# A change to a kernel

A Trainium2 kernel in raw Bass. Each change is traced through the code before it is run; then its result is given, and at the end why.

## The inputs

From the reference program:

~~~python
D_MODEL = 1024
BATCH = 1
SEQ = 256
DEPTH = 2
N_HEADS = 8
QK_NOPE_DIM = 64
QK_ROPE_DIM = 32
V_HEAD_DIM = 64
Q_LORA_RANK = 384
KV_LORA_RANK = 256
ROPE_THETA = 10000.0
Q_BLOCK = 128
CONV_CHANNELS = 512
CONV_WIDTH = 31
POOL_WINDOWS = (2, 4, 8, 16)
POOL_GROUPS = 4
POOL_CHANNELS = 512
POOL_GROUP_DIM = POOL_CHANNELS // POOL_GROUPS
N_BRANCHES = 3
D_FF = -(-8 * D_MODEL // (3 * 256)) * 256
EPS = 1e-6
IN_WIDTHS = (Q_LORA_RANK, KV_LORA_RANK, QK_ROPE_DIM, 2 * CONV_CHANNELS, POOL_CHANNELS, N_BRANCHES * D_MODEL)
D_IN = sum(IN_WIDTHS)
kernel_name = "hybrid_mla_conformer_pool_gated_block"
_drawn_inputs = setup_inputs
def setup_inputs(seed: int = 0) -> dict:
    key = jax.random.key(seed)
    ks = jax.random.split(key, 32)
    L, D = DEPTH, D_MODEL
    def dense(k, shape, fan_in):
        return jax.random.normal(k, shape, jnp.float32) * fan_in ** -0.5
    def gain(k, shape):
        return 1.0 + 0.02 * jax.random.normal(k, shape, jnp.float32)
    x = jax.random.normal(ks[0], (BATCH, SEQ, D), jnp.float32)
    offsets = jax.random.randint(ks[1], (BATCH, 1), 0, 4096, dtype=jnp.int32)
    positions = offsets + jnp.arange(SEQ, dtype=jnp.int32)[None, :]
    return {
        "x": x,
        "positions": positions,
        "mix_norm_pre": gain(ks[2], (L, D)),
        "w_in": dense(ks[3], (L, D, D_IN), D),
        "q_norm": gain(ks[4], (L, Q_LORA_RANK)),
        "w_uq": dense(ks[5], (L, Q_LORA_RANK, N_HEADS * (QK_NOPE_DIM + QK_ROPE_DIM)), Q_LORA_RANK),
        "kv_norm": gain(ks[6], (L, KV_LORA_RANK)),
        "w_uk": dense(ks[7], (L, KV_LORA_RANK, N_HEADS * QK_NOPE_DIM), KV_LORA_RANK),
        "w_uv": dense(ks[8], (L, KV_LORA_RANK, N_HEADS * V_HEAD_DIM), KV_LORA_RANK),
        "w_attn_o": dense(ks[9], (L, N_HEADS * V_HEAD_DIM, D), N_HEADS * V_HEAD_DIM),
        "conv_w": dense(ks[10], (L, CONV_WIDTH, CONV_CHANNELS), CONV_WIDTH),
        "conv_b": 0.02 * jax.random.normal(ks[11], (L, CONV_CHANNELS), jnp.float32),
        "conv_ln_g": gain(ks[12], (L, CONV_CHANNELS)),
        "conv_ln_b": 0.02 * jax.random.normal(ks[13], (L, CONV_CHANNELS), jnp.float32),
        "w_conv_o": dense(ks[14], (L, CONV_CHANNELS, D), CONV_CHANNELS),
        "pool_w": dense(ks[15], (L, POOL_GROUPS, POOL_GROUP_DIM, POOL_GROUP_DIM), POOL_GROUP_DIM),
        "pool_scale": 1.0 + 0.1 * jax.random.normal(ks[16], (L, POOL_CHANNELS), jnp.float32),
        "w_pool_o": dense(ks[17], (L, POOL_CHANNELS, D), POOL_CHANNELS),
        "w_mix_o": dense(ks[18], (L, D, D), D),
        "mix_norm_post": gain(ks[19], (L, D)),
        "ffn_norm_pre": gain(ks[20], (L, D)),
        "w_gate": dense(ks[21], (L, D, D_FF), D),
        "w_up": dense(ks[22], (L, D, D_FF), D),
        "w_down": dense(ks[23], (L, D_FF, D), D_FF),
        "ffn_norm_post": gain(ks[24], (L, D)),
    }
def setup_inputs(seed=0):
    import zlib
    import numpy as np
    out = dict(_drawn_inputs(seed))
    spreads = {}
    factors = {'q_norm': 8.0,
     'kv_norm': 8.0,
     'conv_ln_g': 12.088,
     'conv_ln_b': 21.094,
     'ffn_norm_post': 3.576,
     'pool_scale': 3.719}
    for name, (base, spread) in spreads.items():
        noise = np.random.default_rng([zlib.crc32(name.encode()), seed]).standard_normal(out[name].shape)
        drawn = base * np.exp(spread * noise) if base else spread * noise
        out[name] = __import__('jax').numpy.asarray(drawn.astype(out[name].dtype))
    for name, factor in factors.items():
        out[name] = (out[name] * factor).astype(out[name].dtype)
    return out
~~~

## The kernel

This version passes the check below. Parts that the changes do not touch are left out, as marked.

~~~python
from contextlib import ExitStack
import concourse.bass as bass
import numpy as np
from concourse import mybir
F32 = mybir.dt.float32
F32R = mybir.dt.float32r
I32 = mybir.dt.int32
ALU = mybir.AluOpType
ACT = mybir.ActivationFunctionType
AX_X = mybir.AxisListType.X
P = 128
LAYERS, SEQ, D = 2, 256, 1024
TOK = SEQ // P
# ... lines 14 to 17 left out
Q_RANK, KV_RANK = 384, 256
CONV, TAPS = 512, 31
CT = CONV // P
POOL_WINDOWS = (2, 4, 8, 16)
D_FF = 2816
FT = D_FF // P
# ... lines 24 to 31 left out
(U_G, U_A, U_CQ, U_CKV, U_Q, U_POOL, U_K, U_V, U_GATE, U_POOLO, U_ATTNO, U_CONVO, U_MIX, U_FFN,
# ... lines 33 to 37 left out
BLK = 32
QUADS = P // BLK
HEAD_MOVES = QUADS * (QK // BLK)
# ... lines 41 to 46 left out
PAIR = (("G", "CQ", "Q", "K", "GATE0", "GATE2", "GATE4", "POOLO", "ATTNO", "CONVO", "MIX",
         "F0", "F1", "F2", "F3", "F4", "FL", "DOWN"),
        ("A", "CKV", "POOL", "V", "GATE1", "GATE3", "GATE5", "POOLO", "ATTNO", "CONVO", "MIX",
# ... lines 50 to 52 left out
LAST_UNIT = (
    {"G": 3, "CQ": 11, "Q": 18, "K": 23, "GATE0": 28, "GATE2": 36, "GATE4": 44, "POOLO": 50, "ATTNO": 54,
     "CONVO": 58, "MIX": 68, "F0": 72, "F1": 80, "F2": 88, "F3": 96, "F4": 104, "FL": 112, "DOWN": 134},
    {"A": 7, "CKV": 15, "POOL": 22, "V": 24, "GATE1": 32, "GATE3": 40, "GATE5": 48, "POOLO": 52, "ATTNO": 56,
     "CONVO": 60, "F0": 76, "F1": 84, "F2": 92, "F3": 100, "F4": 108})
FULL = (len(PAIR[0]), len(PAIR[1]) - len(WIDE))
FREED = tuple(len(uses) - len(WIDE) for uses in PAIR)
def freed(pair, use):
    before = PAIR[pair][:PAIR[pair].index(use)]
    return len([u for u in before if u not in WIDE])
# ... lines 63 to 69 stand in the diff
T_USES = len(TP)
HI_OF = [n for n in TP if n[:2] != "HC" and n[0] not in "PV"]
MUL_OF = [n for n in TP if n[0] in "XF"]
TP_FULL = T_USES // 2
# ... lines 74 to 77 left out
STAT_WIDTH = [D, D, Q_RANK, Q_RANK, KV_RANK, KV_RANK, D, D, D, D, D, D]
# ... lines 79 to 81 left out
H_CQ, H_CKV, H_O, H_POOL, H_CONV = 0, 3, 5, 9, 13
STEPS = HEADS // 2 * TOK
TAP_ORDER = [(c, k) for k in range(TAPS) for c in range(CT)]
# ... lines 85 to 91 left out
def unit_scales(u):
    if U_Q <= u < U_POOL:
        return [(0, HEADS * QK, C_QN + u - U_Q)]
# ... lines 95 to 100 left out
def build(nc, W, pool_w, par_d, const_d, gain_d, x_d, xc_d, pos_d, out_d):
    with ExitStack() as ctx:
        def sb(name, shape, dt=F32):
            return ctx.enter_context(nc.sbuf_tensor(name, shape, dt))
        def sem(name):
            return ctx.enter_context(nc.semaphore(name))
# ... lines 107 to 113 left out
        hT_hi = sb("hT_hi", [P, FT, SEQ], F32R)
        hT_lo = sb("hT_lo", [P, FT, SEQ], F32R)
        gain = sb("gain", [P, D])
        const = sb("const", [P, NCONST])
# ... lines 118 to 120 left out
        hcT = sb("hcT", [P, CT, TAPS - 1 + SEQ])
        cacc = sb("cacc", [P, CT, SEQ])
        gates = sb("gates", [P, TOK, 3 * D])
# ... lines 124 to 148 left out
        pooled = sg[:, :, :].rearrange("p t n -> p (t n)").rearrange("p (g n) -> p g n", g=4)
        u_sb, hc = u_hc[:, 0], u_hc[:, 1]
        q_t = gates[:, :, 2 * D:3 * D].rearrange("p t (h s) -> p t h s", h=HEADS)
        k_t = u_hc[:, :, :, :].rearrange("p b c (t h j) -> p (b c) t h j", t=TOK, h=HEADS)
# ... lines 153 to 158 stand in the diff
        hid = u_sb
        x_cols = gates[:, :, 2 * D - KD:3 * D]
        turned, placed = (gates[:, i, 0:D].rearrange("p (q t k j) -> p q t k j", q=QUADS, t=TOK, k=4)
                          for i in range(2))
        cq = gates[:, :, D:D + Q_RANK + CKV_W]
# ... lines 164 to 168 left out
        tp = ctx.enter_context(nc.psum_tensor("tp", [P, 2, 512], F32))
# ... lines 170 to 174 left out
        hi_done = sem("hi_done")
# ... lines 176 to 181 left out
        tp_free = [sem(f"tp_free{b}") for b in range(2)]
# ... lines 183 to 186 left out
        const_in = sem("const_in")
# ... lines 188 to 212 left out
        half_sq = sem("half_sq")
        half_mean = sem("half_mean")
        pad_zero = sem("pad_zero")
        rope_step = sem("rope_step")
# ... lines 217 to 222 stand in the diff
        q_stored = sem("q_stored")
        k_in = [sem(f"k_in{i}") for i in range(2)]
        conv_dve = sem("conv_dve")
        csum_done = sem("csum_done")
# ... lines 227 to 236 left out
        s_done = sem("s_done")
        max_done = sem("max_done")
        exp_done = sem("exp_done")
        inv_done = sem("inv_done")
# ... lines 241 to 246 stand in the diff
        def split3(ap, a):
            return ap.rearrange("p (a b) -> p a b", a=a)
        def f(ap):
            return ap.bitcast(F32)
# ... lines 251 to 260 left out
        def acc_freed(eng, l, b, use):
            eng.wait_ge(free[b], l * FREED[b // 2] + freed(b // 2, use) + 1)
        def tp_filled(eng, l, n):
            eng.wait_ge(tp_full[n % 2], l * TP_FULL + n // 2 + 1 - TP_GIVEN)
        def tp_emptied(eng, l, n):
            eng.wait_ge(tp_free[n % 2], l * (T_USES // 2) + n // 2 + 1)
        def hid_tiles(j):
            return slice(4 * j, min(4 * j + 4, FT))
        def placed_for(j, t):
            k = hid_tiles(j)
            return placed[:, :, t, 0:k.stop - k.start, :].rearrange("p q k j -> p k q j")
        def hid_part(dst, j, t):
            return dst[:, hid_tiles(j), tokens(t)].rearrange("p k (q j) -> p k q j", q=QUADS)
        def move_keys(eng, l, part):
            for h in range(2):
                eng.wait_ge(misc_full[h], l * 2 + 1)
            for i in range(HEAD_MOVES // 2 * part, HEAD_MOVES // 2 * (part + 1)):
                c, q = divmod(i, QUADS)
# ... lines 279 to 284 stand in the diff
            eng.wait_ge(misc_free[b], l * M_USES + use + 1)
        def stat_ready(eng, l, n):
            eng.wait_ge(r_done, l * NSTAT + n + 1)
        def given_x(name):
# ... lines 289 to 293 left out
        def _(sp):
            def load_columns(t):
                edges = (0 if t == 0 else KD, KD + 512, KD + D)
                for h in range(2):
                    c = slice(edges[h], edges[h + 1])
                    sp.dma_start(x_cols[:, t, c], xc_d[t * P:(t + 1) * P, c]).then_inc(xc_in[t][h], 16)
            load_columns(0)
            def load(l, u, width):
                g = l * UNITS + u
                if g >= RING:
                    lo_ready(sp, g - RING)
                sp.dma_start(raw[:, g % RING, 0:width], W[g * P:(g + 1) * P, 0:width]
                             ).then_inc(raw_in[g % RING], 16)
            def load_gain(l, n):
                if l or n:
                    sp.wait_ge(yg_done, l * 8 + n * 4)
                sp.dma_start(gain[:, :], gain_d[l * 2 + n:l * 2 + n + 1, :].to_broadcast((P, D))
                             ).then_inc(gain_in, 16)
            def load_pool_weights(l):
                if l:
                    tp_filled(sp, l - 1, TPN["MT1"])
                sp.dma_start(pw_sb[:, :], pool_w[l * P:(l + 1) * P, :]).then_inc(pw_in, 16)
            def place(l, j, q):
                sp.wait_ge(turn_done, TOK * (l * CHUNKS + j + 1))
                if l or j:
                    sp.wait_ge(hid_lo, TOK * (l * CHUNKS + j))
                width = (hid_tiles(j).stop - 4 * j) * BLK
                for c in range(QUADS):
                    src, dst = (gates[BLK * at:BLK * (at + 1), i, D // QUADS * to:D // QUADS * (to + 1)]
# ... lines 323 to 328 stand in the diff
                    for j in range(CHUNKS):
                        q = u - (U_FFN + 8 * j + 17 if j < FULL_CHUNKS else U_DOWN + 13)
                        if 0 <= q < QUADS:
                            place(l, j, q)
                    if l == 0 and u == U_G + 3:
                        load_columns(1)
                    if l == 0 and u == U_G + 4:
                        for t in range(TOK):
                            sp.dma_start(x[:, t, :], x_d[t * P:(t + 1) * P, :]).then_inc(x_in[t], 16)
                    if u == U_POOL:
# ... lines 339 to 344 stand in the diff
                        load_gain(l, 1)
            for t in range(TOK):
                for h in range(2):
                    sp.wait_ge(x_ready[t], 4 * (LAYERS - 1) + 3 + h)
                    k = slice(512 * h, 512 * (h + 1))
                    sp.dma_start(out_d[t * P:(t + 1) * P, k], x[:, t, k]).then_inc(stored, 16)
            sp.wait_ge(stored, 16 * 2 * TOK)
        @block.tensor
        def _(pe):
# ... lines 354 to 357 left out
            XT, HT = (xT_hi, xT_lo), (hT_hi, hT_lo)
            def tok_mm(g, t, kts, width, banks, srcT, first, last):
                s_hi, s_lo = srcT
                s = g % RING
                for i, kt in enumerate(kts):
                    for j, b in enumerate(banks):
                        c = (i * len(banks) + j) * width
                        mm = mm3(b, s_hi[:, kt, tokens(t)], s_lo[:, kt, tokens(t)],
# ... lines 366 to 370 left out
            for l in range(LAYERS):
# ... lines 372 to 382 left out
                def tp_wait(n):
                    if l * (T_USES // 2) + n // 2:
                        pe.wait_ge(tp_free[n % 2], l * (T_USES // 2) + n // 2)
# ... lines 386 to 388 left out
                def col_group(u0, n, per, width, pair, use, srcT, kt0=0, beside=None, after=None, mid=None, begun=0):
                    for i in range(begun, n):
                        if beside:
                            beside(i)
                        unit_ready(u0 + i)
                        for t in range(TOK):
                            b = 2 * pair + t
                            if i == 0:
                                bank_free(b, use)
                            if t == 1 and i == n - 1 and mid:
                                mid()
                            kts = [kt0 + i * per + k for k in range(per)]
                            mm = tok_mm(base + u0 + i, t, kts, width, [acc[:, b, 0:width]], srcT,
                                        kt0, kt0 + n * per - 1)
                            if t == 1:
                                mm.then_inc(unit_used, 1)
                            elif i == n - 1:
                                mm.then_inc(full[pair], 1)
                        if after:
                            after(i)
                def transposes(n, blocks):
                    b = n % 2
                    tp_wait(n)
                    for i, (src, rows) in enumerate(blocks):
                        mm = pe.transpose(tp[0:rows, b, i * P:(i + 1) * P], src, ident)
                    mm.then_inc(tp_full[b], 1)
                def x_transposes(l, name, t):
                    for h in range(2):
# ... lines 417 to 419 left out
                        if n // 2:
                            pe.wait_ge(tp_free[b], n // 2)
# ... lines 422 to 490 left out
                def last_halves(u0, n, tail):
                    for h in range(2):
                        for i in range(n - tail, n):
                            s = (base + u0 + i) % RING
                            c = slice(512 * h, 512 * (h + 1))
                            mm = mm3(acc[:, 2 + h, :], hT_hi[:, i, tokens(1)], hT_lo[:, i, tokens(1)],
# ... lines 497 to 501 left out
                def wide_group(u0, n, use, srcT, waits, ahead=None):
# ... lines 503 to 512 left out
                    for first, last in [(0, 2)] + [(i, i + 1) for i in range(2, n - 5)] + [(n - 5, n)]:
                        order = (1, 0) if use == "DOWN" and first == 0 else (0, 1)
                        for t in order:
# ... lines 516 to 520 left out
                            for i in range(first, last):
                                waits(i, t)
                                if t == order[0]:
                                    unit_ready(u0 + i)
                                elif i == n - 2 and ahead:
                                    ahead()
# ... lines 527 to 542 stand in the diff
                col_group(U_CKV, 4, 2, CKV_W, 1, "CKV", XT, beside=cq_transposes)
                for i in range(3):
                    unit_ready(U_Q + i)
                    for t in range(TOK):
                        if i == 0:
                            tp_emptied(pe, l, TPN["CQ0"] + t)
                            bank_free(t, "Q")
                            misc_wait(t, M_Q)
                        mm = tok_mm(base + U_Q + i, t, [i], 384, [acc[:, t, 0:384], misc[:, t, 0:384]], HT, 0, 2)
# ... lines 552 to 555 left out
                for t in range(TOK):
                    acc_freed(pe, l, 2 + t, "CKV")
                    transposes(TPN["CKV0"] + t, [(cq[:, t, c * P:(c + 1) * P], P) for c in range(3, 5)])
                col_group(U_POOL, 4, 2, 512, 1, "POOL", XT)
                for t in range(TOK):
                    tp_emptied(pe, l, TPN["CKV0"] + t)
                col_group(U_K, 1, 2, 512, 0, "K", HT, kt0=H_CKV)
                for t in range(TOK):
                    acc_freed(pe, l, 2 + t, "POOL")
# ... lines 565 to 577 left out
                col_group(U_V, 1, 2, 512, 1, "V", HT, kt0=H_CKV)
                def pool_products():
                    pe.wait_ge(pw_in, 16 * (l + 1))
                    for h in range(2):
                        misc_emptied(pe, l, h, M_D)
                        n = TPN["MT0"] + h
                        tp_wait(n)
                        for g in range(2 * h, 2 * h + 2):
                            mm = pe.matmul(tp[:, n % 2, (g % 2) * SEQ:(g % 2 + 1) * SEQ],
                                           pw_sb[:, g * P:(g + 1) * P], pooled[:, g, :], start=True, stop=True)
                        mm.then_inc(tp_full[n % 2], 1)
                def scores(n):
                    hp, t = n // 2, n % 2
                    keys = (t + 1) * P
                    if n == 0:
                        pe.wait_ge(q_stored, QUADS * (l + 1))
# ... lines 594 to 605 left out
                def p_transposes(n):
                    t = n % 2
                    pe.wait_ge(exp_done, l * STEPS + (n + 1))
                    transposes(TPN[f"P{n}"], [(probs[:, n % 2, i, k * P:(k + 1) * P], P)
                                              for i in range(2) for k in range(t + 1)])
                def weighted_values(n):
# ... lines 612 to 614 left out
                    tp_wait(TPN[f"V{n}"])
# ... lines 616 to 687 left out
                wide_group(U_MIX, KD, "MIX", XT, mix_waits, lambda: x_transposes(l, "F", 0))
# ... lines 689 to 700 left out
        def _(act):
            act.dma_start(raw[:, 0, :], W[0:P, :]).then_inc(first_in, 16)
            act.preload_act_table(ACT.Sigmoid)
            for l in range(LAYERS):
                base = l * UNITS
                def hi(u):
# ... lines 707 to 711 left out
                    for first, end, col in unit_scales(u) or [(0, width, None)]:
                        by = 1.0 if col is None else par[:, l, col:col + 1]
                        ins = act.activation(w_hi[:, s, first:end], raw[:, s, first:end], ACT.Copy, scale=by)
                    ins.then_inc(hi_done, 1)
                def his(first, last):
                    for u in range(first, last):
                        hi(u)
# ... lines 719 to 729 left out
                def hi_scaled(name, dst):
                    act.wait_ge(mul_done, l * len(MUL_OF) + MUL_OF.index(name) + 1)
                    w = dst.shape[1] * dst.shape[2]
                    src = given_x(name) if l == 0 and name[0] == "X" else tp[:, TPN[name] % 2, 0:w]
                    act.activation(dst, split3(src, dst.shape[1]), ACT.Copy).then_inc(tp_hi, 1)
                def hi_T(name, dst, by=1.0):
                    n = TPN[name]
                    tp_filled(act, l, n)
                    w = dst.shape[1] * dst.shape[2]
                    act.activation(dst, split3(tp[0:dst.shape[0], n % 2, 0:w], dst.shape[1]), ACT.Copy, scale=by
# ... lines 740 to 743 left out
                def x_square(n, t, count):
                    act.wait_ge(x_ready[t], count)
                    square(n, x[:, t, :])
                def entry(u0, name, n, post, at, r_post, count):
                    wide_square(at, r_post, 0, post)
                    his(u0, u0 + 3)
                    for h in range(2):
                        hi_scaled(f"{name}{h}", xT_hi[:, 4 * h:4 * h + 4, tokens(0)])
                    his(u0 + 3, u0 + 4)
                    wide_square(at, r_post + 1, 1, post)
                    his(u0 + 4, u0 + 5)
                    x_square(n, 0, count)
                    for h in range(2):
                        hi_scaled(f"{name}{2 + h}", xT_hi[:, 4 * h:4 * h + 4, tokens(1)])
                    x_square(n + 1, 1, count)
                if l == 0:
                    def hi_first(h):
                        c = slice(512 * h, 512 * (h + 1))
                        act.wait_ge(first_in, 16)
                        act.activation(w_hi[:, 0, c], raw[:, 0, c], ACT.Copy).then_inc((first_hi, hi_done)[h], 1)
                    hi_first(0)
                    hi_scaled("X0", xT_hi[:, 0:4, tokens(0)])
                    hi_first(1)
                    his(1, 2)
                    hi_scaled("X1", xT_hi[:, 4:8, tokens(0)])
                    his(2, 4)
                    for h in range(2):
                        hi_scaled(f"X{2 + h}", xT_hi[:, 4 * h:4 * h + 4, tokens(1)])
                    his(4, 5)
# ... lines 773 to 776 left out
                    entry(U_G, "X", R_X, "DOWN", l - 1, R_DOWN, l * 4)
                his(5, 6)
                bank(0, "G")
                act.activation(sg[:, 0, :], acc[:, 0, :], ACT.Sigmoid, scale=stat(R_X)).then_inc(free[0], 1)
                his(6, 8)
# ... lines 782 to 800 stand in the diff
                for t in range(TOK):
                    acc_freed(act, l, t, "CQ")
                    square(R_CQ + t, cq[:, t, 0:Q_RANK])
                for t in range(TOK):
                    hi_T(f"CQ{t}", hT_hi[:, H_CQ:H_CQ + 3, tokens(t)])
                his(17, 20)
                for t in range(TOK):
                    bank(2 + t, "CKV")
                    act.activation(cq[:, t, Q_RANK:Q_RANK + CKV_W], acc[:, 2 + t, 0:CKV_W], ACT.Copy,
                                   scale=rstd(l, R_X + t)).then_inc(free[2 + t], 1)
                his(20, 22)
                for t in range(TOK):
                    acc_freed(act, l, 2 + t, "CKV")
                    square(R_CKV + t, cq[:, t, Q_RANK:Q_RANK + KV_RANK])
                for t in range(TOK):
                    hi_T(f"CKV{t}", hT_hi[:, H_CKV:H_CKV + 2, tokens(t)])
# ... lines 817 to 823 left out
                his(22, 23)
                act.wait_ge(ssq_done, l * NSTAT + R_MIX)
                for half_ in range(2):
                    for t in range(TOK):
                        bank(t, "Q")
                        src, done = ((acc, free), (misc, misc_free))[half_]
                        act.activation(q_sb[:, t, 384 * half_:384 * (half_ + 1)], src[:, t, 0:384], ACT.Copy,
                                       scale=stat(R_CQ + t)).then_inc(done[t], 1)
                his(23, 26)
                for t in range(TOK):
                    bank(2 + t, "POOL")
                    act.activation(u_sb[:, t, :], acc[:, 2 + t, :], ACT.Copy,
                                   scale=rstd(l, R_X + t)).then_inc(free[2 + t], 1)
                def store_q(q):
                    act.wait_ge(q_in, 16 * HEAD_MOVES * (l + 1))
                    src = placed_q[q][0:QK, :].rearrange("p (t h j) -> p t h j", t=TOK, h=HEADS)
                    act.activation(q_t[0:QK, :, :, q * BLK:(q + 1) * BLK], src, ACT.Copy).then_inc(q_stored, 1)
                his(26, 27)
                for t in range(TOK):
                    bank(t, "K")
                    act.activation(k_sb[:, t, :].rearrange("p (h d) -> p h d", h=HEADS)[:, :, 0:NOPE],
                                   acc[:, t, :].rearrange("p (h d) -> p h d", h=HEADS), ACT.Copy,
# ... lines 846 to 848 left out
                for h in range(2):
                    act.wait_ge(misc_full[h], l * 2 + 1)
                    act.activation(pooled[:, 2 * h:2 * h + 2, :], split3(misc[:, h, :], 2),
                                   ACT.Copy).then_inc(misc_free[h], 1)
                his(27, 28)
                for t in range(TOK):
                    bank(2 + t, "V")
                    act.activation(v_sb[:, t, :], acc[:, 2 + t, :], ACT.Copy,
                                   scale=rstd(l, R_CKV + t)).then_inc(free[2 + t], 1)
                his(28, 29)
# ... lines 859 to 861 left out
                def conv_silu():
                    act.wait_ge(scaled_done, l + 1)
                    for c in range(CT):
                        act.activation(sq[:, c, :], xc[:, c, :], ACT.Silu, scale=par[:, l, C_LG + c:C_LG + c + 1],
                                       bias=par[:, l, C_LB + c:C_LB + c + 1]).then_inc(csilu, 1)
                    act.wait_ge(csilu, l * CT + CT)
                    act.activation(hT_hi[:, H_CONV:H_CONV + CT, :], sq[:, :, :], ACT.Copy).then_inc(conv_hi, 1)
                def store_p(m):
# ... lines 870 to 874 left out
                    act.activation(pT[:, m % 2, 0:blocks, :], split3(tp[:, n % 2, 0:blocks * P], blocks),
                                   ACT.Copy).then_inc(tp_free[n % 2], 1)
# ... lines 877 to 925 left out
                def hi_hidden(j):
                    act.wait_ge(place_in, 16 * QUADS * QUADS * (l * CHUNKS + j + 1))
                    for t in range(TOK):
                        act.activation(hid_part(hT_hi, j, t), placed_for(j, t), ACT.Copy).then_inc(hid_hi, 1)
# ... lines 930 to 968 left out
        def _(dve):
            dve.memset(diag[:, :], 0.0).then_inc(zeros_set, 1)
            dve.memset(hcT[:, :, 0:TAPS - 1], 0.0).then_inc(pad_zero, 1)
# ... lines 972 to 989 left out
            for l in range(LAYERS):
                base = l * UNITS
                def lo(u):
                    g = base + u
                    if on_pool(g):
                        return
                    s, width = g % RING, unit_width(u)
                    dve.wait_ge(hi_done, g + 1)
                    for first, end, col in unit_scales(u) or []:
                        ins = dve.scalar_tensor_tensor(
                            out=w_lo[:, s, first:end], in0=raw[:, s, first:end], scalar=par[:, l, col:col + 1],
                            in1=f(w_hi[:, s, first:end]), op0=ALU.mult, op1=ALU.subtract)
                    if not unit_scales(u):
                        ins = dve.tensor_tensor(w_lo[:, s, 0:width], raw[:, s, 0:width], f(w_hi[:, s, 0:width]),
                                                ALU.subtract)
                    ins.then_inc(lo_done, 1)
                def los(first, last):
                    for u in range(first, last):
                        lo(u)
# ... lines 1009 to 1020 left out
                def lo_T(name, dst, src_hi):
                    n = TPN[name]
                    hi_stored(dve, l, n)
                    a = dst.shape[1]
                    src = given_x(name) if l == 0 and name[0] == "X" else tp[0:dst.shape[0], n % 2, 0:a * dst.shape[2]]
                    dve.tensor_tensor(dst, split3(src, a), f(src_hi), ALU.subtract).then_inc(tp_free[n % 2], 1)
                def x_parts(name, t, col, between=None):
# ... lines 1028 to 1031 left out
                    for h in range(2):
                        k = slice(4 * h, 4 * h + 4)
                        lo_T(f"{name}{2 * t + h}", xT_lo[:, k, tokens(t)], xT_hi[:, k, tokens(t)])
# ... lines 1035 to 1037 left out
                def rope(dst, src):
# ... lines 1039 to 1042 left out
                    a, b = (buf[:, 0:TOK * n * ROPE].rearrange("p (t n d) -> p t n d", t=TOK, n=n)
                            for buf in (rope_a, rope_b))
# ... lines 1045 to 1051 left out
                    return dve.tensor_tensor(dst, a, b, ALU.add)
                tapped = [0]
                def taps(count):
                    for c, k in TAP_ORDER[tapped[0]:tapped[0] + count]:
                        i = l * len(TAP_ORDER) + tapped[0]
                        src = hcT[:, c, k:k + SEQ]
                        w = par[:, l, C_CW + c * TAPS + k:C_CW + c * TAPS + k + 1]
                        if k == 0:
                            ins = dve.tensor_scalar(cacc[:, c, :], src, w, par[:, l, C_CB + c:C_CB + c + 1],
                                                    ALU.mult, ALU.add)
                        else:
                            dve.wait_ge(conv_dve, i - CT + 1)
                            ins = dve.scalar_tensor_tensor(out=cacc[:, c, :], in0=src, scalar=w, in1=cacc[:, c, :],
                                                           op0=ALU.mult, op1=ALU.add)
                        ins.then_inc(conv_dve, 1)
                        tapped[0] += 1
                if l:
                    post_norm(l - 1, 0, 1)
                    x_parts("X", 0, C_PRE)
                    los(0, 4)
                    post_norm(l - 1, 1, 1)
                    los(4, 5)
                    x_parts("X", 1, C_PRE)
                else:
                    def parts(h, t):
                        k = slice(4 * h, 4 * h + 4)
                        lo_T(f"X{2 * t + h}", xT_lo[:, k, tokens(t)], xT_hi[:, k, tokens(t)])
# ... lines 1079 to 1083 left out
                    scaled("X0", 4, P, C_PRE)
                    scaled("X1", 4, P, C_PRE + 4)
# ... lines 1086 to 1089 left out
                    los(1, 2)
                    scaled("X2", 4, P, C_PRE)
                    los(2, 3)
                    scaled("X3", 4, P, C_PRE + 4)
                    los(3, 4)
                    for h in range(2):
                        parts(h, 1)
                    los(4, 5)
                los(5, 11)
                for t in range(TOK):
                    bank(2 + t, "A")
                    acc_freed(dve, l, t, "G")
# ... lines 1102 to 1126 stand in the diff
                los(22, 23)
                taps(2)
                if l == 0:
                    dve.wait_ge(tables, 1)
                for t in range(TOK):
                    acc_freed(dve, l, t, "Q")
# ... lines 1133 to 1135 left out
                def turn_heads(src, dst, done):
                    v = src[:, :, :].rearrange("p t (h d) -> p t h d", h=HEADS)
                    for c in range(QK // BLK):
                        dve.transpose(dst[c].rearrange("p (t h j) -> p t h j", t=TOK, h=HEADS),
                                      v[:, :, :, c * BLK:(c + 1) * BLK]).then_inc(done, 1)
                los(23, 24)
                dve.wait_ge(q_roped, l + 1)
                turn_heads(q_sb, turned_q, q_turned)
                los(24, 25)
                for t in range(TOK):
                    acc_freed(dve, l, 2 + t, "CKV")
                k0 = Q_RANK + KV_RANK
# ... lines 1148 to 1150 left out
                taps(3)
                los(25, 26)
                taps(3)
                dve.wait_ge(k_roped, l + 1)
# ... lines 1155 to 1164 stand in the diff
                                      ALU.subtract).then_inc(misc_free[0], 1)
                    misc_emptied(dve, l, 0, M_STAT)
                    dve.sem_inc(centred, 1)
                def conv_var():
# ... lines 1169 to 1171 left out
                    for t in range(TOK):
                        dve.tensor_scalar(diag[:, tokens(t)], ident, crstd[:, t:t + 1], float(CONV),
                                          ALU.mult, ALU.mult).then_inc(diag_done, 1)
                def conv_scale():
                    dve.wait_ge(spread, l + 1)
                    dve.tensor_tensor(xc, xc, misc[:, 1:2, 0:SEQ].to_broadcast((P, CT, SEQ)),
# ... lines 1178 to 1180 left out
                def conv_parts():
                    dve.wait_ge(conv_hi, l + 1)
                    dve.tensor_tensor(hT_lo[:, H_CONV:H_CONV + CT, :], sq[:, :, :],
                                      f(hT_hi[:, H_CONV:H_CONV + CT, :]), ALU.subtract).then_inc(conv_lo, 1)
                def maxima(n):
# ... lines 1186 to 1189 left out
                    own = split3(misc[:, n % 2, 0:2 * keys], 2)[:, :, keys - P:keys]
# ... lines 1191 to 1193 left out
                    dve.tensor_reduce(nmx[:, n % 2, :], split3(misc[:, n % 2, 0:2 * keys], 2), AX_X, ALU.max,
# ... lines 1195 to 1198 left out
                def divide(m):
                    hp, t = m // 2, m % 2
                    n = TPN[f"V{m}"]
                    tp_filled(dve, l, n)
                    dve.wait_ge(inv_done, l * STEPS + (m + 1))
                    dve.tensor_tensor(split3(o_sb[:, t, 2 * hp * VDIM:2 * (hp + 1) * VDIM], 2),
                                      split3(tp[:, n % 2, 0:2 * VDIM], 2),
                                      rinv[:, m % 2, :].unsqueeze(2).to_broadcast((P, 2, VDIM)),
                                      ALU.mult).then_inc(tp_free[n % 2], 1)
                for i in range(GATES):
# ... lines 1209 to 1217 left out
                    lo(U_GATE + 4 + i)
                    if i == MT_AFTER:
                        for h in range(2):
                            k = slice(H_POOL + 2 * h, H_POOL + 2 * h + 2)
                            lo_T(f"MT{h}", hT_lo[:, k, :], hT_hi[:, k, :])
                    if i in O_AFTER:
# ... lines 1224 to 1230 stand in the diff
                    bank(b, use)
                    g = gates[:, t, branch * D + 512 * h:branch * D + 512 * (h + 1)]
                    return dve.scalar_tensor_tensor(out=g, in0=g, scalar=1.0, in1=acc[:, b, :],
                                                    op0=ALU.add, op1=ALU.mult)
# ... lines 1235 to 1237 left out
                def merge(h):
                    for t in range(TOK):
                        acc_freed(dve, l, 2 * h + t, "CONVO")
                        dve.wait_ge(summed, l * 4 + (2 * h + t + 1))
                        g = gates[:, t, D + 512 * h:D + 512 * (h + 1)]
                        dve.tensor_tensor(gates[:, t, 512 * h:512 * (h + 1)], g,
                                          gates[:, t, 2 * D + 512 * h:2 * D + 512 * (h + 1)],
                                          ALU.add).then_inc(merged, 1)
                los(53, 54)
                conv_var()
                los(54, 55)
                gate_both(2, 0, "POOLO")
                los(55, 56)
# ... lines 1251 to 1253 left out
                los(56, 58)
                gate_both(0, 0, "ATTNO")
                los(58, 60)
                gate_both(0, 1, "ATTNO")
                los(60, 62)
                gate_both(1, 0, "CONVO")
                merge(0)
                los(62, 63)
                def lo_m(n):
# ... lines 1263 to 1265 left out
                    hi_stored(dve, l, TPN[name])
                    dve.scalar_tensor_tensor(out=xT_lo[:, k, tokens(t)], in0=split3(tp[:, TPN[name] % 2, :], 4),
                                             scalar=0.5, in1=f(xT_hi[:, k, tokens(t)]), op0=ALU.mult,
                                             op1=ALU.subtract).then_inc(tp_free[TPN[name] % 2], 1)
# ... lines 1270 to 1272 left out
                los(63, 64)
                merge(1)
                los(64, 67)
                for n in range(2, 4):
                    lo_m(n)
                los(67, 69)
                post_norm(l, 0, 0)
                x_parts("F", 0, C_PREF)
                los(69, 73)
                post_norm(l, 1, 0)
                los(73, 74)
                x_parts("F", 1, C_PREF)
                los(74, 81)
                def turn(j, b):
                    tiles = hid_tiles(j).stop - 4 * j
                    if l or j:
                        dve.wait_ge(place_in, 16 * QUADS * QUADS * (l * CHUNKS + j))
                    for t in range(TOK):
                        dve.wait_ge(free[b + t], l * FREED[b // 2] + freed(b // 2, f"F{j}" if j < 5 else "FL") + 1)
                        dve.transpose(turned[:, :, t, 0:tiles, :].rearrange("p q k j -> p k q j"),
                                      hid[:, t, 0:tiles * P].rearrange("p (k q j) -> p k q j", k=tiles, q=QUADS)
# ... lines 1294 to 1336 left out
        def _(pool):
# ... lines 1338 to 1362 left out
            for l in range(LAYERS):
# ... lines 1364 to 1373 left out
                def lo(u):
                    g = base + u
                    assert on_pool(g)
                    s = g % RING
                    pool.wait_ge(hi_done, g + 1)
                    pool.tensor_tensor(w_lo[:, s, :], raw[:, s, :], f(w_hi[:, s, :]), ALU.subtract
                                       ).then_inc(pool_lo, 1)
                if l == 0:
                    pool.wait_ge(hi_done, 5)
                    pool.dma_start(const[:, 0:K_ONE], const_d[:, 0:K_ONE]).then_inc(const_in, 16)
# ... lines 1384 to 1400 left out
                if l == 0:
                    pool.wait_ge(const_in, 16)
# ... lines 1403 to 1408 left out
                pool.wait_ge(q_turned, (l + 1) * (QK // BLK))
# ... lines 1410 to 1532 left out
~~~

## The check

Each version is built for the chip and then run in the instruction-level simulator with its race detector on. The run must end, and the outputs must be finite and agree with the reference within bounds. A version can fail by a data race, a semaphore race, a deadlock, NaN or inf, wrong values, a read of memory that it has not written, or a refusal by the build. The simulator fills memory that was never written with NaN and refuses most reads of bytes that still belong to an earlier tile. The race detector takes semaphore waits and drains, with what follows from them, as order. Queue order serves between TensorE's matmuls and transposes, except in the row-tile case below; on another engine it does not order a compute instruction's write after an earlier compute instruction's read, whatever the distance. It also counts as data races, when nothing orders them, two engines on one PSUM bank and 32-partition quadrant, reads included; two matmuls from different row tiles of one tiling mode into one bank and quadrant; and two Pool instructions in which different Q7 cores both read or both write the same 16 partitions, the cores being counted from each operand's start partition. A wait on an engine's compute instruction covers its earlier compute instructions. Most reads of SBUF or PSUM bytes last written under another tensor's name are refused, padding included.

## Change 1, to the kernel above

~~~diff
--- before.py
+++ after.py
@@ -63,7 +63,7 @@
 def fulls(pair, use):
     upto = PAIR[pair][:PAIR[pair].index(use) + 1]
     return len([u for u in upto if pair == 0 or u not in WIDE])
-TP = (["X0", "X1", "X2", "X3", "HC0", "HC1", "CQ0", "CQ1", "CKV0", "CKV1",
+TP = (["X0", "X1", "X2", "X3", "CQ0", "CQ1", "CKV0", "CKV1",
        "MT0", "MT1", *(f"{piece}{n}" for n in range(8) for piece in "PV"), "O0", "O1",
        "M0", "M1", "M2", "M3", "F0", "F1", "F2", "F3"])
 TPN = {name: n for n, name in enumerate(TP)}
@@ -153,6 +153,7 @@
         turned_q = [gates[:, i // 2, 512 * (i % 2):512 * (i % 2 + 1)] for i in range(QK // BLK)]
         turned_k = [gates[:, 0, D:D + 512], gates[:, 1, D:D + 512], gates[:, 0, D + 512:2 * D]]
         placed_q = [qk_flat[:, 512 * i:512 * (i + 1)] for i in range(QUADS - 1)] + [gates[:, 1, 512:1024]]
+        turned_h, placed_h = (gates[:, i, 0:TOK * CONV] for i in range(2))
         rope_a, rope_b = hc[:, 0, :], hc[:, 1, :]
         xc = hc[:, :, :].rearrange("p t n -> p (t n)").rearrange("p (c n) -> p c n", c=CT)
         sq = sg[:, :, :].rearrange("p t n -> p (t n)").rearrange("p (c n) -> p c n", c=CT)
@@ -217,6 +218,10 @@
         q_roped = sem("q_roped")
         k_roped = sem("k_roped")
         k_nope = sem("k_nope")
+        h_turned = sem("h_turned")
+        h_out = sem("h_out")
+        h_in = sem("h_in")
+        h_stored = sem("h_stored")
         q_turned = sem("q_turned")
         k_turned = sem("k_turned")
         q_in = sem("q_in")
@@ -241,6 +246,7 @@
         summed = sem("summed")
         merged = sem("merged")
         stored = sem("stored")
+        between_h = nc.dram_tensor("between_h", (QUADS, P, TOK * P), F32, kind="Internal").ap()
         block = ctx.enter_context(nc.Block())
         def tokens(t):
             return slice(t * P, (t + 1) * P)
@@ -279,6 +285,9 @@
                 eng.wait_ge(k_turned, l * (QK // BLK) + c + 1)
                 eng.dma_start(u_hc[BLK * c:BLK * (c + 1), q // 2, q % 2, :], turned_k[c][BLK * q:BLK * (q + 1), :]
                               ).then_inc(k_in[part], 16)
+        def h_blocks(buf, t):
+            return buf.rearrange("p (q t k j) -> p q t k j", q=QUADS, t=TOK, k=CT)[:, :, t, :, :].rearrange(
+                "p q k j -> p k q j")
         def hi_stored(eng, l, n):
             eng.wait_ge(tp_hi, l * len(HI_OF) + HI_OF.index(TP[n]) + 1)
         def misc_emptied(eng, l, b, use):
@@ -323,6 +332,15 @@
                                 .rearrange("p (t n) -> p t n", t=TOK)[:, :, 0:width]
                                 for i, at, to in ((0, q, c), (1, c, q)))
                     sp.dma_start(dst, src).then_inc(place_in, 16)
+            def blocks_out(between, turned, ready, count, out):
+                sp.wait_ge(ready, count)
+                sp.dma_start(between.rearrange("q p m -> p q m"),
+                             turned.rearrange("p (q m) -> p q m", q=QUADS)).then_inc(out, 16)
+            def blocks_in(between, placed, out, count, landed):
+                sp.wait_ge(out, 16 * count)
+                for q in range(QUADS):
+                    sp.dma_start(placed[BLK * q:BLK * (q + 1), :].rearrange("f (a m) -> f a m", a=QUADS),
+                                 between[q].rearrange("(a f) m -> f a m", a=QUADS)).then_inc(landed, 16)
             for l in range(LAYERS):
                 for u in range(0 if l else 1, UNITS):
                     load(l, u, unit_width(u))
@@ -339,6 +357,10 @@
                         load_pool_weights(l)
                     if u == U_GATE + 5:
                         move_keys(sp, l, 1)
+                    if u == U_Q:
+                        blocks_out(between_h, turned_h, h_turned, TOK * (l + 1), h_out)
+                    if u == U_Q + 1:
+                        blocks_in(between_h, placed_h, h_out, l + 1, h_in)
                     if u == U_CQ:
                         load_gain(l, 0)
                     if u == U_FFN + 12:
@@ -527,16 +549,11 @@
                                 one(i, t, t == order[1])
                 first_group(U_G, "X", "G", "A")
                 col_group(U_A, 4, 2, 512, 1, "A", XT, begun=1 if l else 0)
-                def hc_transposes(i):
-                    if i == 1:
+                col_group(U_CQ, 4, 2, Q_RANK, 0, "CQ", XT)
+                def cq_transposes(i):
+                    if i == 2:
                         if l == 0:
                             pe.wait_ge(const_in, 16)
-                        for t in range(TOK):
-                            acc_freed(pe, l, 2 + t, "A")
-                            transposes(TPN["HC0"] + t, [(hc[:, t, c * P:(c + 1) * P], P) for c in range(CT)])
-                col_group(U_CQ, 4, 2, Q_RANK, 0, "CQ", XT, beside=hc_transposes)
-                def cq_transposes(i):
-                    if i == 2:
                         for t in range(TOK):
                             acc_freed(pe, l, t, "CQ")
                             transposes(TPN["CQ0"] + t, [(cq[:, t, c * P:(c + 1) * P], P) for c in range(3)])
@@ -782,19 +799,18 @@
                 bank(1, "G")
                 act.activation(sg[:, 1, :], acc[:, 1, :], ACT.Sigmoid, scale=stat(R_X + 1)).then_inc(free[1], 1)
                 act.preload_act_table(ACT.Tanh if l else ACT.Sin)
-                his(8, 12)
-                if l == 0:
-                    act.wait_ge(pad_zero, 1)
-                for t in range(TOK):
-                    n = TPN["HC0"] + t
-                    tp_filled(act, l, n)
-                    act.activation(hcT[:, :, TAPS - 1 + t * P:TAPS - 1 + (t + 1) * P],
-                                   split3(tp[:, n % 2, :], CT), ACT.Copy).then_inc(tp_free[n % 2], 1)
-                his(12, 16)
+                his(8, 16)
                 for t in range(TOK):
                     bank(t, "CQ")
                     act.activation(cq[:, t, 0:Q_RANK], acc[:, t, 0:Q_RANK], ACT.Copy,
                                    scale=rstd(l, R_X + t)).then_inc(free[t], 1)
+                if l == 0:
+                    act.wait_ge(pad_zero, 1)
+                act.wait_ge(h_in, 16 * QUADS * (l + 1))
+                for t in range(TOK):
+                    dst = hcT[:, :, TAPS - 1 + t * P:TAPS - 1 + (t + 1) * P]
+                    act.activation(dst.rearrange("p k (q j) -> p k q j", q=QUADS), h_blocks(placed_h, t), ACT.Copy
+                                   ).then_inc(h_stored, 1)
                 if l == 0:
                     act.wait_ge(par_in, 16)
                 his(16, 17)
@@ -1102,25 +1118,21 @@
                     stat_ready(dve, l, R_X + t)
                     dve.scalar_tensor_tensor(out=hc[:, t, :], in0=acc[:, 2 + t, :], scalar=rstd(l, R_X + t),
                                              in1=sg[:, t, :], op0=ALU.mult, op1=ALU.mult).then_inc(free[2 + t], 1)
-                los(11, 12)
-                for t in range(TOK):
-                    tp_emptied(dve, l, TPN["HC0"] + t)
+                for t in range(TOK):
+                    acc_freed(dve, l, 2 + t, "A")
+                    dve.transpose(h_blocks(turned_h, t), hc[:, t, :].rearrange("p (k q j) -> p k q j", k=CT, q=QUADS)
+                                  ).then_inc(h_turned, 1)
+                los(11, 17)
+                for t in range(TOK):
+                    lo_T(f"CQ{t}", hT_lo[:, H_CQ:H_CQ + 3, tokens(t)], hT_hi[:, H_CQ:H_CQ + 3, tokens(t)])
+                dve.wait_ge(h_stored, TOK * (l + 1))
                 if l == 0:
                     dve.wait_ge(par_in, 16)
-                taps(4)
-                los(12, 13)
+                los(17, 18)
                 taps(3)
-                for u in range(13, 16):
-                    lo(u)
-                    taps(2)
-                los(16, 17)
-                for t in range(TOK):
-                    lo_T(f"CQ{t}", hT_lo[:, H_CQ:H_CQ + 3, tokens(t)], hT_hi[:, H_CQ:H_CQ + 3, tokens(t)])
-                los(17, 18)
-                taps(1)
                 for u in range(18, 22):
                     lo(u)
-                    taps(2)
+                    taps(3)
                 for t in range(TOK):
                     lo_T(f"CKV{t}", hT_lo[:, H_CKV:H_CKV + 2, tokens(t)], hT_hi[:, H_CKV:H_CKV + 2, tokens(t)])
                 taps(3)
@@ -1155,10 +1167,9 @@
                 dve.wait_ge(k_nope, (l + 1) * TOK)
                 turn_heads(k_sb, turned_k, k_turned)
                 los(26, 27)
-                taps(2)
                 for u in range(27, 29):
                     lo(u)
-                    taps(5)
+                    taps(2)
                 def conv_centre():
                     dve.wait_ge(misc_full[0], l * 2 + 2)
                     dve.tensor_tensor(xc, cacc[:, :, :], misc[:, 0:1, 0:SEQ].to_broadcast((P, CT, SEQ)),
@@ -1224,7 +1235,7 @@
                         half_ = O_AFTER.index(i)
                         k = slice(H_O + 2 * half_, H_O + 2 * half_ + 2)
                         lo_T(f"O{half_}", hT_lo[:, k, :], hT_hi[:, k, :])
-                    taps(4)
+                    taps(4 if i < 8 else 5)
                 assert tapped[0] == len(TAP_ORDER), tapped
                 def gate(branch, h, t, use):
                     b = 2 * h + t
~~~

### Trace

1. The diff, hunk by hunk.
 - `TP` loses "HC0" and "HC1", so the `tp` bank use numbers move.
 - `turned_h` and `placed_h` name `gates[:, 0, 0:1024]` and `gates[:, 1, 0:1024]`.
 - New semaphores `h_turned`, `h_out`, `h_in`, `h_stored`; new DRAM tensor `between_h` of (4, 128, 256).
 - `h_blocks` views a 1024-wide buffer as (q t k j).
 - SP gains `blocks_out` at `U_Q` and `blocks_in` at `U_Q + 1`.
 - PE loses `hc_transposes`; the `const_in` wait moves to `cq_transposes`.
 - ACT fills `hcT` from `placed_h` after the CQ drains.
 - DVE transposes `hc` in 32x32 blocks, waits on `h_stored`, and its tap counts change in three places.

2. Do the `tp` counters survive? New TP: 4 X, 2 CQ, 2 CKV, 2 MT, 16 P/V, 2 O, 4 M, 4 F = 36. Before it was 38. Two adjacent names left, one per bank, so every later name keeps its bank parity. CQ0 becomes n=4, bank 0, and waits for `tp_free[0]` at 2 in layer 0, which X0 and X2 supply. `T_USES // 2` is 18, with 18 increments per bank per layer. `HI_OF` already left out names starting "HC". The counts agree.

3. Which waits left with the PE block? `acc_freed(pe, l, 2 + t, "A")` guarded the read of `hc`, which PE no longer reads. `col_group` still calls `bank_free(b, use)` for CKV. `const_in` now precedes the CQ transposes, the first printed use of `ident` on PE in the layer. The earlier `tp_emptied(dve, ..."HC0")` gave DVE the order after ACT's `hcT` writes; `dve.wait_ge(h_stored, TOK * (l + 1))` takes that place ahead of the first `taps`.

4. Is the data mapped correctly? Input `hc[:, t, :]` is (k, q, j) with sizes 4, 4, 32. The VectorE transpose works in independent 32x32 blocks, as the Trainium skill states in VectorE: DVE Perf Modes. With p = 32a+f, output `turned_h[32a+f, (q,t,k,j)]` is token 128t+32a+j, channel 128k+32q+f. `blocks_out` makes `between_h[q, 32a+f, (t,k,j)]` from it, [128, 4, 256] on both sides. `blocks_in` for q writes `placed_h[32q+f, (a, m)]` from `between[q]` row 32a+f, [32, 4, 256] on both sides. ACT reads `h_blocks(placed_h, t)` as [P, k, a, j] and writes `hcT[32q+f, k, 30 + 128t + 32a + j]`. Example: t=1, a=2, j=5, k=3, q=1, f=7 gives token 197, channel 423, `hcT[39, 3, 227]`; 30+197=227 and 384+39=423. The mapping is right.

5. Are the DMA operands legal? On the SBUF sides dim 0 is the partition, with later dims inside the row (4 x 256 within 1024). The rearranged partition step is on the DRAM side only. Last dims are contiguous 1 KiB runs. The transpose and the ACT copies have three free dims, as the FFN `turn` and `hid_part` operations do. All operands stay in SBUF or DRAM.

6. Is the chain ordered? DVE's `hc` write increments `free[2 + t]`; DVE then waits `acc_freed(dve, l, 2 + t, "A")` before its transpose reads. `h_turned` reaches 2 in layer 0 and 4 in layer 1; SP waits for the same. `h_out` gets 16 per layer, `h_in` 4 x 16 = 64 per layer, and ACT waits for 64 and 128. Four DMAs share `h_in`, but only the full sum is waited for, and layer 1's start is behind layer 0's `h_stored`. No partial count is used, so the warning on the DMA page about shared semaphores does not bite.

7. Can overlaid bytes be hit too early? `cq` is columns 1024 to 1696 and `x_cols` is 2040 upward, so neither touches 0:1024. `turned_q` and `rope_a`/`rope_b` are written by DVE after its `h_stored` wait, which follows the `h_out` DMA reads and the ACT reads. DVE's earlier read of `hc` is thus ordered through SP and ACT, not by queue. `placed_q[3]` is loaded after `q_turned`, later still. In layer 1, `turned` and `placed` from FFN were last read before the hidden parts reached the DOWN matmuls, and DVE passes `post_norm(l - 1, ...)` on their result before writing `turned_h`. `between_h` is rewritten in layer 1 only after layer 0's `h_in`. The outputs of the left-out `square` helper and the rope-table scratch cannot be seen.

8. Does lo(16) read `par` before its wait? `los(11, 17)` now runs above `dve.wait_ge(par_in, 16)`, and unit 16 is `U_Q`, whose scale column lies in `par`. But ACT waits `par_in` before `his(16, 17)`, and lo(16) waits `hi_done >= g + 1`. The order follows through ACT.

9. Is the zero padding visible to DVE? ACT waits `pad_zero` before its `hcT` copies, then increments `h_stored`, which DVE waits for. The memset is ordered before the taps. Layer 1's overwrite of `hcT` follows DVE's layer-0 taps through `h_turned`.

10. Is there a cycle? SP at u=16 has loaded the units up to 16 (in layer 0 from unit 1) and waits for DVE's transposes, which need units up to 10 split and the A group, units 4..7. At u=17 SP first loads 17, needing lo(17-RING). DVE's lo(11)..lo(15) need only hi(11)..hi(15), which ACT issues in `his(8, 16)` before its `h_in` wait. For any ring of two or more slots the needed lo is at most 15. DVE's lo(16) waits for ACT beyond `h_in`, but SP does not need lo(16) for that. PE's `cq_transposes` needs the CQ drains, which ACT now does before waiting on `h_in`. No cycle closes.

11. Are all taps issued, and in time? Needed: 31 x 4 = 124. Before the gate loop the printed lines give 3 + 12 + 3 + 2 + 3 + 3 + 4 = 30. The loop has 24 trips, as lo(29)..lo(52) precedes `los(53, 54)`: 8 x 4 + 16 x 5 = 112. Slicing caps the total at 124, so the assert holds. The end moves: old 45 + 4 per trip reached 124 in trip i=19; now 62 after i=7, then 5 per trip reaches 122 at i=19 and 124 at i=20.

12. Does one trip later matter? `conv_centre` waits `misc_full[0]` for sums over `cacc`. Its call and PE's sums are in left-out lines. A call at the top of trip 20 would wait for sums that lack two taps and would deadlock; a call later would not. The printed lines do not decide this, and raising the rate to 5 keeps three spare trips.

13. Weighing: mapping, counters, operand legality and overlays close on printed lines. The riskiest new access is `turned_q` and rope scratch over `turned_h`, `placed_h` and `hc`, closed by `dve.wait_ge(h_stored, TOK * (l + 1))`. The remaining doubts are the later tap finish, which would show as a hang, and unseen users of `gates[:, :, 0:1024]`. The forecast is a pass.

Verdict before the run: it passes the check (chance of passing: 77 in 100).

### Result

The version passed the check.

## Why change 1 passed

A near version failed with a data race:

~~~text
RaceCondition: Single-core race (core 0)
READ(const) without proper synchronization with prior op WRITE(const) that updates const_in to 16, but this READ only waited on const_in >= 0. The prior op is SDMA packets on SWDGE queue 0 (qPoolDynamic) engines 0,1,2,3,4,5,6,7,8,9,10,11,12,13,14,15 (#0 on engine 0).
Prior Instruction I-8331 :  PL DMACopy wait:S[hi_done]>=5 out=[dt.float32@const_set:[[1936, 128], [1, 144]]] in=[dt.float32@consts_set:[[1936, 128], [1, 144]]] queue=qPoolDynamic mode=Copy oob_is_err=True cce_op=AluOpType.bypass single_packet=False ant_dge_precooked=False  update:S[const_in]+=16
[cut]
~~~

From that version to this one:

~~~diff
--- before.py
+++ after.py
@@ -553,4 +553,6 @@
                 def cq_transposes(i):
                     if i == 2:
+                        if l == 0:
+                            pe.wait_ge(const_in, 16)
                         for t in range(TOK):
                             acc_freed(pe, l, t, "CQ")
~~~

The easiest place to break was the deleted `hc_transposes`. It held `if l == 0: pe.wait_ge(const_in, 16)`, and later PE readers of `ident` relied on that wait without one of their own. The change deletes the block but puts `pe.wait_ge(const_in, 16)` into `cq_transposes`, ahead of `transposes(TPN["CQ0"] + t, ...)`, now the first printed PE use of `ident` in layer 0.

The near version differs only by those two lines. Its run reports a READ of `const` that waited on `const_in >= 0`, against `I-8331`, the Pool DMA that waits for `hi_done` at 5 and writes 144 columns from the first, matching `pool.dma_start(const[:, 0:K_ONE], ...)`. The message does not name the reader; it is likely the CQ transpose taking `ident` from `const`.

The deciding rule comes from the check text and the message: a DMA's write is ordered with a reader only through semaphore waits and drains, with what follows from them. The DMA skill page agrees: only the full 16 means that the data has landed. One wait in layer 0 serves the later PE reads.

The new path is ordered as well: `h_turned`, `h_out`, `h_in`, `h_stored`, with `dve.wait_ge(h_stored, TOK * (l + 1))` ahead of the taps and of the reuse of `turned_h`.

On a chip. No chip run of this version is shown, and a pass in the simulator leaves that open.

The trace in hindsight. The forecast was right. Step 3 decided it: it listed the waits that left with the PE block and found `const_in` moved ahead of the CQ transposes, which is exactly what the near version lacks. Step 13 ranked the reuse guarded by `h_stored` as riskier; no run shown leaves that line out. Recounted and correct: 36 uses in `TP`, 64 per layer on `h_in`, 30 printed taps before the gate loop, and 124 reached at i=20. Step 12 rested on left-out lines (the place of `conv_centre` and the PE sums), and step 7 on the unseen `square` helper; the pass settles both doubts for the simulator.

To carry over. When a change deletes a block that held an engine's one-time wait for constants, find that engine's next reader of those constants and check that the wait now stands before it.
